# Gated linear attention: one shared score buffer for both directions, with the diagonal scaled on GpSimd

A Trainium2 kernel in raw Bass, reviewed for correctness before it was run.

## The reference

~~~python
import jax, jax.numpy as jnp
from jax import lax
import numpy as np
D_MODEL = 1024
BATCH = 1
SEQ = 128
DEPTH = 1
DEC_BATCH = 1
DEC_SEQ = 512
PAST_LEN = 128
GRID_W = 64
D_MIX = D_MODEL
GLA_HEADS = 4
GLA_WIDTH = D_MIX // 2
GLA_DV = GLA_WIDTH // GLA_HEADS
GLA_DK = GLA_DV // 2
GLA_LOWRANK = 16
GLA_GATE_NORM = 16.0
GLA_CHUNK = 64
SGU_WIDTH = D_MIX - GLA_WIDTH
SGU_GROUPS = 4
SGU_CH = SGU_WIDTH // SGU_GROUPS
SGU_CHUNK = 128
N_EXPERTS = 16
EC_CAPACITY_FACTOR = 2
D_EXPERT = 2048
EPS = 1e-6
QK_W = GLA_HEADS * GLA_DK
OFF_Q = 0
OFF_K = OFF_Q + QK_W
OFF_V = OFF_K + QK_W
OFF_G = OFF_V + GLA_WIDTH
OFF_AF = OFF_G + GLA_WIDTH
OFF_AB = OFF_AF + GLA_LOWRANK
OFF_U = OFF_AB + GLA_LOWRANK
OFF_SV = OFF_U + SGU_WIDTH
D_IN = OFF_SV + SGU_WIDTH
kernel_name = "hybrid_gla_sgu_ecmoe_diffusion_step"
def rmsnorm(x, w):
    xf = x.astype(jnp.float32)
    y = xf * lax.rsqrt(jnp.mean(xf * xf, axis=-1, keepdims=True) + EPS)
    return (y * w.astype(jnp.float32)).astype(x.dtype)
def grid_sincos(n_tokens, dtype):
    rows = n_tokens // GRID_W
    r = jnp.broadcast_to(jnp.arange(rows, dtype=jnp.float32)[:, None], (rows, GRID_W)).reshape(-1)
    col = jnp.broadcast_to(jnp.arange(GRID_W, dtype=jnp.float32)[None, :], (rows, GRID_W)).reshape(-1)
    nf = D_MODEL // 4
    omega = 1.0 / (10000.0 ** (jnp.arange(nf, dtype=jnp.float32) / nf))
    def emb(p):
        a = p[:, None] * omega[None, :]
        return jnp.concatenate([jnp.sin(a), jnp.cos(a)], axis=-1)
    return jnp.concatenate([emb(r), emb(col)], axis=-1).astype(dtype)
def gla_chunked(q, k, v, log_a, s0):
    b, T, H, DK = q.shape
    DV = v.shape[-1]
    n = T // GLA_CHUNK
    f32 = jnp.float32
    q = q.astype(f32).reshape(b, n, GLA_CHUNK, H, DK)
    k = k.astype(f32).reshape(b, n, GLA_CHUNK, H, DK)
    v32 = v.astype(f32).reshape(b, n, GLA_CHUNK, H, DV)
    cum = jnp.cumsum(log_a.astype(f32).reshape(b, n, GLA_CHUNK, H, DK), axis=2)
    qe = q * jnp.exp(cum)
    ke = k * jnp.exp(-cum)
    mask = jnp.tril(jnp.ones((GLA_CHUNK, GLA_CHUNK), dtype=bool))
    att = jnp.einsum('bnihd,bnjhd->bnhij', qe, ke)
    att = jnp.where(mask[None, None, None], att, 0.0)
    o_intra = jnp.einsum('bnhij,bnjhe->bnihe', att, v32)
    last = cum[:, :, -1]
    kd = k * jnp.exp(last[:, :, None] - cum)
    ds = jnp.einsum('bnjhd,bnjhe->bnhde', kd, v32)
    def step(S, inp):
        dec, d = inp
        return dec[..., None] * S + d, S
    s_fin, s_starts = lax.scan(step, s0.astype(f32),
                               (jnp.moveaxis(jnp.exp(last), 1, 0), jnp.moveaxis(ds, 1, 0)))
    o_inter = jnp.einsum('bnihd,nbhde->bnihe', qe, s_starts)
    out = (o_intra + o_inter).reshape(b, T, H, DV)
    return out.astype(v.dtype), s_fin.astype(v.dtype)
def sgu_chunked(u_in, v_in, norm_w, ws, bs):
    b, T, _ = u_in.shape
    u = jax.nn.gelu(u_in)
    v = rmsnorm(jax.nn.gelu(v_in).reshape(b, T, SGU_GROUPS, SGU_CH), norm_w.reshape(SGU_GROUPS, SGU_CH))
    v = v.reshape(b, T // SGU_CHUNK, SGU_CHUNK, SGU_GROUPS, SGU_CH)
    vm = jnp.einsum('gpq,bnqgc->bnpgc', ws, v) + bs.T[None, None, :, :, None]
    return u * vm.reshape(b, T, SGU_WIDTH)
def ec_moe(x, router_w, w1, w3, w2):
    b, T, D = x.shape
    N = b * T
    xf = x.reshape(N, D)
    probs = jax.nn.softmax(jnp.matmul(xf.astype(jnp.float32), router_w.astype(jnp.float32)), axis=-1)
    cap = EC_CAPACITY_FACTOR * N // N_EXPERTS
    gates, idx = lax.top_k(probs.T, cap)
    xe = xf[idx]
    h = jax.nn.silu(jnp.einsum('ecd,edf->ecf', xe, w1)) * jnp.einsum('ecd,edf->ecf', xe, w3)
    ye = jnp.einsum('ecf,efd->ecd', h, w2) * gates[..., None].astype(x.dtype)
    out = jnp.zeros_like(xf).at[idx.reshape(-1)].add(ye.reshape(-1, D))
    return out.reshape(b, T, D)
def trunk_layer(x, mod, s0_f, s0_b, norm1_w, w_in, wa2_f, ba_f, wa2_b, ba_b, gla_norm_w,
                sgu_norm_w, sgu_ws, sgu_bs, w_out, norm2_w, router_w, w1, w3, w2):
    b, T, _ = x.shape
    shift1, scale1, gate1, shift2, scale2, gate2 = jnp.split(mod[:, None, :].astype(x.dtype), 6, axis=-1)
    h = rmsnorm(x, norm1_w) * (1.0 + scale1) + shift1
    p = jnp.matmul(h, w_in)
    q = p[..., OFF_Q:OFF_Q + QK_W].reshape(b, T, GLA_HEADS, GLA_DK) * (GLA_DK ** -0.5)
    k = p[..., OFF_K:OFF_K + QK_W].reshape(b, T, GLA_HEADS, GLA_DK)
    v = p[..., OFF_V:OFF_V + GLA_WIDTH].reshape(b, T, GLA_HEADS, GLA_DV)
    g = p[..., OFF_G:OFF_G + GLA_WIDTH]
    la_f = jax.nn.log_sigmoid((jnp.matmul(p[..., OFF_AF:OFF_AF + GLA_LOWRANK], wa2_f) + ba_f).astype(jnp.float32)) / GLA_GATE_NORM
    la_b = jax.nn.log_sigmoid((jnp.matmul(p[..., OFF_AB:OFF_AB + GLA_LOWRANK], wa2_b) + ba_b).astype(jnp.float32)) / GLA_GATE_NORM
    la_f = la_f.reshape(b, T, GLA_HEADS, GLA_DK)
    la_b = la_b.reshape(b, T, GLA_HEADS, GLA_DK)
    o_f, s_f = gla_chunked(q, k, v, la_f, s0_f)
    o_b, s_b = gla_chunked(jnp.flip(q, 1), jnp.flip(k, 1), jnp.flip(v, 1), jnp.flip(la_b, 1), s0_b)
    o = rmsnorm(o_f + jnp.flip(o_b, 1), gla_norm_w).reshape(b, T, GLA_WIDTH) * jax.nn.silu(g)
    s = sgu_chunked(p[..., OFF_U:OFF_U + SGU_WIDTH], p[..., OFF_SV:OFF_SV + SGU_WIDTH], sgu_norm_w, sgu_ws, sgu_bs)
    x = x + gate1 * jnp.matmul(jnp.concatenate([o, s], axis=-1), w_out)
    h2 = rmsnorm(x, norm2_w) * (1.0 + scale2) + shift2
    x = x + gate2 * ec_moe(h2, router_w, w1, w3, w2)
    return x, s_f, s_b
def setup_inputs(seed: int = 0) -> dict:
    key = jax.random.key(seed)
    ks = jax.random.split(key, 32)
    f32 = jnp.float32
    nrm = lambda i, shape, s: jax.random.normal(ks[i], shape, f32) * s
    st_shape = (DEC_BATCH, DEPTH, GLA_HEADS, GLA_DK, GLA_DV)
    return {
        "x_prompt": nrm(0, (BATCH, SEQ, D_MODEL), 1.0),
        "x_sample": nrm(1, (DEC_BATCH, DEC_SEQ, D_MODEL), 1.0),
        "state_gla_fwd": nrm(2, st_shape, 0.5),
        "state_gla_bwd": nrm(3, st_shape, 0.5),
        "c": nrm(4, (DEC_BATCH, D_MODEL), 1.0),
        "c_ctx": nrm(5, (D_MODEL,), 1.0),
        "ada_w": nrm(6, (DEPTH, D_MODEL, 6 * D_MODEL), 0.5 * D_MODEL ** -0.5),
        "ada_b": nrm(7, (DEPTH, 6 * D_MODEL), 0.02),
        "norm1_w": 1.0 + nrm(8, (DEPTH, D_MODEL), 0.02),
        "w_in": nrm(9, (DEPTH, D_MODEL, D_IN), D_MODEL ** -0.5),
        "gla_wa2_f": nrm(10, (DEPTH, GLA_LOWRANK, QK_W), GLA_LOWRANK ** -0.5),
        "gla_ba_f": nrm(11, (DEPTH, QK_W), 0.1),
        "gla_wa2_b": nrm(12, (DEPTH, GLA_LOWRANK, QK_W), GLA_LOWRANK ** -0.5),
        "gla_ba_b": nrm(13, (DEPTH, QK_W), 0.1),
        "gla_norm_w": 1.0 + nrm(14, (DEPTH, GLA_DV), 0.02),
        "sgu_norm_w": 1.0 + nrm(15, (DEPTH, SGU_WIDTH), 0.02),
        "sgu_ws": nrm(16, (DEPTH, SGU_GROUPS, SGU_CHUNK, SGU_CHUNK), SGU_CHUNK ** -0.5),
        "sgu_bs": 1.0 + nrm(17, (DEPTH, SGU_GROUPS, SGU_CHUNK), 0.02),
        "w_out": nrm(18, (DEPTH, D_MIX, D_MODEL), D_MIX ** -0.5),
        "norm2_w": 1.0 + nrm(19, (DEPTH, D_MODEL), 0.02),
        "router_w": nrm(20, (DEPTH, D_MODEL, N_EXPERTS), D_MODEL ** -0.5),
        "exp_w1": nrm(21, (DEPTH, N_EXPERTS, D_MODEL, D_EXPERT), D_MODEL ** -0.5),
        "exp_w3": nrm(22, (DEPTH, N_EXPERTS, D_MODEL, D_EXPERT), D_MODEL ** -0.5),
        "exp_w2": nrm(23, (DEPTH, N_EXPERTS, D_EXPERT, D_MODEL), D_EXPERT ** -0.5),
        "final_norm_w": 1.0 + nrm(24, (D_MODEL,), 0.02),
    }
def reference(x_prompt, x_sample, state_gla_fwd, state_gla_bwd, c, c_ctx, ada_w, ada_b, norm1_w, w_in,
              gla_wa2_f, gla_ba_f, gla_wa2_b, gla_ba_b, gla_norm_w, sgu_norm_w, sgu_ws, sgu_bs, w_out,
              norm2_w, router_w, exp_w1, exp_w3, exp_w2, final_norm_w):
    def layer_params(l):
        return (norm1_w[l], w_in[l], gla_wa2_f[l], gla_ba_f[l], gla_wa2_b[l], gla_ba_b[l], gla_norm_w[l],
                sgu_norm_w[l], sgu_ws[l], sgu_bs[l], w_out[l], norm2_w[l], router_w[l],
                exp_w1[l], exp_w3[l], exp_w2[l])
    xp = x_prompt
    zero_state = jnp.zeros((xp.shape[0], GLA_HEADS, GLA_DK, GLA_DV), xp.dtype)
    ctx_f, ctx_b = [], []
    for l in range(DEPTH):
        mod_ctx = (jnp.matmul(jax.nn.silu(c_ctx), ada_w[l]) + ada_b[l])[None, :]
        xp, s_f, s_b = trunk_layer(xp, mod_ctx, zero_state, zero_state, *layer_params(l))
        ctx_f.append(s_f)
        ctx_b.append(s_b)
    y_prompt = rmsnorm(xp, final_norm_w)
    new_state_gla_fwd = jnp.stack(ctx_f, axis=1)
    new_state_gla_bwd = jnp.stack(ctx_b, axis=1)
    xs = x_sample + grid_sincos(x_sample.shape[1], x_sample.dtype)[None]
    for l in range(DEPTH):
        mod = jnp.matmul(jax.nn.silu(c), ada_w[l]) + ada_b[l]
        xs, _, _ = trunk_layer(xs, mod, state_gla_fwd[:, l], state_gla_bwd[:, l], *layer_params(l))
    y_sample = rmsnorm(xs, final_norm_w)
    return (y_prompt, y_sample, new_state_gla_fwd, new_state_gla_bwd)
_drawn_inputs = setup_inputs
def setup_inputs(seed=0):
    import zlib
    import numpy as np
    out = dict(_drawn_inputs(seed))
    spreads = {}
    factors = {'state_gla_fwd': 8.0,
     'state_gla_bwd': 8.0,
     'gla_norm_w': 8.0,
     'sgu_norm_w': 8.0,
     'sgu_bs': 8.0,
     'norm2_w': 8.0,
     'final_norm_w': 2.873}
    for name, (base, spread) in spreads.items():
        noise = np.random.default_rng([zlib.crc32(name.encode()), seed]).standard_normal(out[name].shape)
        drawn = base * np.exp(spread * noise) if base else spread * noise
        out[name] = __import__('jax').numpy.asarray(drawn.astype(out[name].dtype))
    for name, factor in factors.items():
        out[name] = (out[name] * factor).astype(out[name].dtype)
    return out
~~~

## The kernel before

This version passed the check below.

Parts that the change does not touch are left out, as marked.

~~~python
from contextlib import ExitStack
import numpy as np
import concourse.bass as bass
from concourse import mybir
ALU = mybir.AluOpType
ACT = mybir.ActivationFunctionType
F32 = mybir.dt.float32
I32 = mybir.dt.int32
U32 = mybir.dt.uint32
AX_X = mybir.AxisListType.X
P = 128
D = 1024
KT = D // P
SAMPLE, PROMPT = 512, 128
TILES = (SAMPLE + PROMPT) // P
ST = SAMPLE // P
TOK = SAMPLE + PROMPT
HEADS, DK, DV = 4, 64, 128
CH = 64
CHUNKS = TOK // CH
SCH = SAMPLE // CH
LOWRANK = 16
GATE_NORM = 16.0
GROUPS = 4
EXPERTS = 16
FE = 2048
CAP_S, CAP_P = 2 * SAMPLE // EXPERTS, 2 * PROMPT // EXPERTS
SLOTS = CAP_S + CAP_P
GRID_W = 64
EPS = 1e-6
LAST = EXPERTS - 1
COL_QK, COL_V, COL_G, COL_A, COL_U, COL_SV = 0, 512, 1024, 1536, 1568, 2080
BANKS = 8
ADA_ORDER = [0, 2, 1, 3] + list(range(4, 12))
CHUNK_F = 4096
RING = 6
TRUNK_RING = 3
V_ADAB, V_C, V_CCTX, V_N1, V_BS, V_BA, V_GLAW, V_ROWS = 0, 48, 56, 64, 72, 76, 80, 81
SHIFT1, SCALE1, GATE1, SHIFT2, SCALE2, GATE2 = 0, 8, 16, 24, 32, 40
def shape_constants():
    j = np.arange(P)[:, None]
    i = np.arange(P)[None, :]
    same = (j // CH) == (i // CH)
    ident = np.eye(P, dtype=np.float32)
    fwd = (same & (j <= i)).astype(np.float32)
    bwd = (same & (j >= i)).astype(np.float32)
    keep = np.broadcast_to((np.arange(TOK) % CH != 0).astype(np.float32), (P, TOK))
    table = np.concatenate([ident, fwd, bwd, keep], axis=1).astype(np.float32)
    nf = D // 4
    omega = (1.0 / (np.float32(10000.0) ** (np.arange(nf, dtype=np.float32) / np.float32(nf)))).astype(np.float32)
    def emb(n):
        a = np.arange(n, dtype=np.float32)[:, None] * omega[None, :]
        return np.concatenate([np.sin(a), np.cos(a)], axis=-1).astype(np.float32)
    return table, emb(SAMPLE // GRID_W), emb(GRID_W)
FIRST_KT, LATE_KT = (0, 1, 2, 3), (4, 5, 6, 7)
PLACED = {("out", ST, 0): 0, ("out", ST, 1): 1, ("pS",): 2, ("adaR", 11): 3, ("g2", 0): 4, ("g2", 2): 5, ("slotsS",): 7,
          ("adaT", 11): 6, ("g2", 1): 2, ("g2", 3): 3, ("XS", 0): 4, ("XS", 1): 7, ("hT", ST, 0): 5,
          ("hT", ST, 1): 6, ("logit", ST): 4, ("pP",): 7, ("slots",): 5, ("XP",): 6}
def job_numbers():
    names = [("posC",)] + [("posR", t) for t in range(ST)] + [("vec",)]
    names += [("adaR", 0)] + [("xT", k) for k in LATE_KT] + [("xTp", h) for h in range(2)]
    names += [("adaR", 2), ("adaT", 0)] + [("xT", k) for k in FIRST_KT] + [("adaT", 2)]
    names += [("qkS", m) for m in range(4)] + [("adaR", 1), ("adaT", 1), ("adaR", 3), ("adaT", 3)]
    names += [("qkP",), ("adaR", 4), ("wsT",)]
# ... lines 65 to 68 left out
    names += [("u", t) for t in range(TILES)]
    names += [(name, t) for t in range(2) for name in ("attF", "attB")] + [("g1", qd) for qd in range(4)]
    names += [("adaT", 6), ("adaR", 7)]
    names += [("sv", 0), ("sv", 1), ("mix", 0), ("o", 0)] + [(name, t - i) for t in range(2, TILES) for i, name in enumerate(("sv", "mix"))]
    names += [("adaT", 7), ("adaR", 8), ("adaR", 9), ("mix", ST)] + [("adaT", 8), ("adaT", 9), ("bias_two",), ("mT", 0, 0), ("mT", 0, 1), ("bias",)]
    for t in range(2, TILES + 1):
        if t < TILES:
            names += [("attF", t), ("attB", t)]
        names += [("o", t - 1), ("out", t - 2, 0)]
        names += [("adaR", 10)] * (t == 3) + [("adaT", 10)] * (t == 4)
# ... lines 79 to 88 left out
    for name in names:
        bank = PLACED.get(name)
        if bank is None:
            bank, turn = turn % BANKS, turn + 1
        numbers[name] = in_bank[bank] * BANKS + bank
        in_bank[bank] += 1
    return numbers, in_bank
JOB, TRUNK_IN_BANK = job_numbers()
ROLES = [["R1_0"], ["R3_0"], ["R1_1"], ["R3_1"], ["R1_2"], ["R3_2"], ["Y_A"], ["Y_B"]]
ROLE_BANK = {role: b for b, roles in enumerate(ROLES) for role in roles}
# ... lines 99 to 101 left out
OUT_ORDER = [ST] + list(range(ST))
PART = 32
PADDED = 3 * PART
PARTS = 3
EXPERT_CHUNKS = [(which, k2) for k2 in range(KT // 2) for which in range(2)]
ADA = [("ada", 512 * c) for c in range(12)]
EXTRA = ("first", "second")
TRUNK_CHUNKS = [(ADA[0], 0), (ADA[2], 1), (("in", COL_QK), 2), (ADA[1], "first"), (ADA[3], "second"), (ADA[4], 0), (("in", COL_V), 1),
                (ADA[5], 2), (("in", COL_G), 0), (ADA[6], 1), (("in", COL_U), 2), (ADA[7], 0), (("in", COL_SV), 1), (ADA[8], 2),
                (ADA[9], 0), (("out", 0), 1), (("out", 512), 2), (ADA[10], 0), (ADA[11], 0)]
CHUNK_OF = {c: n for n, (c, slot) in enumerate(TRUNK_CHUNKS)}
CHUNK_SLOT = [slot for c, slot in TRUNK_CHUNKS]
def loads_up_to(n):
    return CHUNK_SLOT[:n + 1].count(CHUNK_SLOT[n])
def chunk_before(slot, n):
    before = [i for i in range(n) if CHUNK_SLOT[i] == slot]
    return before[-1] if before else None
EXPERT_SLOT = [3, 4, 5, 0, 1, 2]
LOADS_BEFORE = [CHUNK_SLOT.count(s) for s in range(RING)]
EXPERT_LOADS = 12
def trunk_kernel(nc, x_prompt, x_sample, s0_f, s0_b, c, c_ctx, ada_w, ada_b, norm1_w, w_in, wa2_f, ba_f,
                 wa2_b, ba_b, gla_norm_w, sgu_norm_w, sgu_ws, sgu_bs, w_out, norm2_w, router_w, w1, w3, w2,
                 final_norm_w, table, pos_row, pos_col, y_prompt, y_sample, new_f, new_b):
    with ExitStack() as ctx:
        def sb(name, cols):
            return ctx.enter_context(nc.sbuf_tensor(name, [P, cols], F32))
        def sem(name):
            return ctx.enter_context(nc.semaphore(name))
        ring = sb("ring", RING * CHUNK_F)
        consts = sb("consts", 3 * P + TOK)
        ident = consts[:, 0:P]
        mask_f = consts[:, P:2 * P].bitcast(I32)
        mask_b = consts[:, 2 * P:3 * P].bitcast(I32)
        keep = consts[:, 3 * P:3 * P + TOK]
        vecs = sb("vecs", 96)
# ... lines 137 to 142 left out
        amp1 = sb("amp1", 2 * KT)[:].rearrange("p (k w) -> p k w", w=2)
        amp2 = sb("amp2", 2 * KT)[:].rearrange("p (k w) -> p k w", w=2)
        router = sb("router", KT * EXPERTS)[:].rearrange("p (k e) -> p k e", e=EXPERTS)
        bias_rows = sb("bias_rows", 2 * EXPERTS)[:].rearrange("p (w e) -> p w e", w=2)
        router_amp = sb("router_amp", 2 * KT * EXPERTS)[:].rearrange("p (w k e) -> p w k e", w=2, e=EXPERTS)
        x = sb("x", TILES * D)[:].rearrange("p (t d) -> p t d", t=TILES)
        feat = sb("feat", TILES * D)
        hT = feat[:].rearrange("p (k n) -> p k n", k=KT)
        xn2 = feat[:].rearrange("p (t d) -> p t d", t=TILES)
        probs = sb("probs", TILES * EXPERTS)[:].rearrange("p (t e) -> p t e", t=TILES)
        stats = sb("stats", 160)
        logits = sb("logits", TILES * EXPERTS)[:].rearrange("p (t e) -> p t e", t=TILES)
        chunk_decay = sb("chunk_decay", HEADS * CHUNKS)[:].rearrange("p (h n) -> p h n", h=HEADS)
        up = TRUNK_RING * CHUNK_F
        q = ring[:, up:up + 2560].rearrange("p (h n) -> p h n", h=HEADS)
        k = ring[:, up + 2560:up + 5120].rearrange("p (h n) -> p h n", h=HEADS)
        v = ring[:, up + 5120:up + 7680].rearrange("p (t n) -> p t n", t=TILES)
        g = ring[:, up + 7680:up + 10240].rearrange("p (t n) -> p t n", t=TILES)
        att = ring[:, up + 10240:up + 12288].rearrange("p (b d h n) -> p b d h n", b=2, d=2, h=HEADS)
        extra = {"first": ring[:, up + 4096:up + 8192], "second": ring[:, up + 8192:up + 12288]}
        pos_r = ring[0:SAMPLE // GRID_W, up:up + 512]
        pos_c = ring[0:GRID_W, up + 512:up + 1024]
        both = sb("both", 15872)
        z = both[:, 0:2560]
        cum = both[:, 2560:5120]
        rem = both[:, 5120:7680]
        states = both[:, 0:5120].rearrange("p (n h e) -> p n h e", n=CHUNKS, h=HEADS)
        xn = both[:, 0:5120].rearrange("p (t d) -> p t d", t=TILES)
        gate1_rows = both[:, 5120:7168].rearrange("p (w d) -> p w d", w=2)
        kd = both[:, 7680:10240].rearrange("p (t h d) -> p t h d", t=TILES, h=HEADS)
        a_up = both[:, 7680:8192].rearrange("p (h n) -> p h n", h=HEADS)
        aT = both[:, 8192:8832]
        w_a = both[:, 8832:9088].rearrange("p (k n) -> p k n", k=KT)
        vec_rows = both[:, 9088:9216]
        ws = both[:, 9216:9728].rearrange("p (g n) -> p g n", g=GROUPS)
        o_tok = both[:, 7680:8704].rearrange("p (b n) -> p b n", b=2)
        o_sq = both[:, 8704:9216]
# ... lines 180 to 224 left out
        psum = ctx.enter_context(nc.psum_tensor("psum", [P, BANKS, 512], F32))
        xn2_dram = nc.dram_tensor("xn2_dram", [TOK, D], F32, kind="Internal").ap()
        acc_dram = nc.dram_tensor("acc_dram", [TOK, D], F32, kind="Internal").ap()
# ... lines 228 to 251 left out
        xq_turned = sem("xq_turned")
        xe_ready = sem("xe_ready")
        vecs2_loaded = sem("vecs2_loaded")
        sel_ready = sem("sel_ready")
        slots_ready = sem("slots_ready")
        ident_loaded = sem("ident_loaded")
        consts_loaded = sem("consts_loaded")
        vecs_loaded = sem("vecs_loaded")
        ws_loaded = sem("ws_loaded")
        x_loaded = [sem(f"x_loaded{t}") for t in range(TILES)]
        pos_loaded = sem("pos_loaded")
        wa_zeroed = sem("wa_zeroed")
        wa_loaded = sem("wa_loaded")
        router_loaded = sem("router_loaded")
        sguw_loaded = sem("sguw_loaded")
        s0_loaded = sem("s0_loaded")
        final_loaded = sem("final_loaded")
        pool_zeroed = sem("pool_zeroed")
        vec_step = sem("vec_step")
        act_step = sem("act_step")
        vec_expert_step = sem("vec_expert_step")
        vec_final_step = sem("vec_final_step")
        silu_c_ready = sem("silu_c_ready")
        x_pos_ready = sem("x_pos_ready")
        x_squared = sem("x_squared")
        x_recip = sem("x_recip")
        x_rs = sem("x_rs")
        xn_ready = sem("xn_ready")
        mod_ready = sem("mod_ready")
        hs_act = sem("hs_act")
        hs_dve = sem("hs_dve")
        hp_act = sem("hp_act")
        hp_dve = sem("hp_dve")
        z_ln = sem("z_ln")
        cum_ready = sem("cum_ready")
        rem_ready = sem("rem_ready")
        exp_cum = sem("exp_cum")
# ... lines 289 to 344 left out
        def chunk(slot):
            return ring[:, slot * CHUNK_F:(slot + 1) * CHUNK_F]
        def wait_trunk_chunk(pe, n):
            slot = CHUNK_SLOT[n]
# ... lines 349 to 389 left out
        def _(sp):
# ... lines 391 to 397 left out
            for n, ((name, col), slot) in enumerate(TRUNK_CHUNKS):
# ... lines 399 to 401 left out
                if n == 5:
                    sp.dma_start(qk_slot[:, 4:8, :], qk_second).then_inc(slot_loaded[2], 16)
                if slot not in EXTRA and chunk_before(slot, n) is not None:
                    wait_trunk_chunk_read(sp, chunk_before(slot, n))
                src = {"ada": ada_k, "in": in_k, "out": out_k}[name][:, :, col:col + 512]
# ... lines 407 to 460 left out
            sp.wait_ge(last_saved, 32)
        @block.gpsimd
        def _(pool):
            nc.gpsimd.memset(silu_c, 0.0).then_inc(silu_c_zeroed, 1)
            nc.gpsimd.memset(a_up, 0.0).then_inc(wa_zeroed, 1)
            pool.wait_ge(wa_zeroed, 1)
            pool.wait_ge(mod_ready, 2)
            for gr in range(4):
                lo = gr * PART
                pool.dma_start(a_up[lo:lo + LOWRANK, :, 0:DK], wa2_f[0].rearrange("r (h n) -> r h n", n=DK)).then_inc(wa_loaded, 16)
                pool.dma_start(a_up[lo + LOWRANK:lo + 2 * LOWRANK, :, DK:P], wa2_b[0].rearrange("r (h n) -> r h n", n=DK))\
                    .then_inc(wa_loaded, 16)
            pool.dma_start(w_a, in_k[:, :, COL_A:COL_A + 2 * LOWRANK]).then_inc(wa_loaded, 16)
            pool.dma_start(router, router_w[0].rearrange("(p k) e -> p k e", k=KT)).then_inc(router_loaded, 16)
            for i, src in enumerate((norm2_w[0], ada_b[0, 128 * SHIFT2:128 * SHIFT2 + D], ada_b[0, 128 * SCALE2:128 * SCALE2 + D])):
                pool.dma_start(vecs2[:, i, :], src.rearrange("(p k) -> p k", k=KT)).then_inc(vecs2_loaded, 16)
            pool.dma_start(sgu_w, sgu_norm_w.to_broadcast([P, 512])).then_inc(sguw_loaded, 16)
            wait_filled(pool, JOB["adaR", 3])
            nc.gpsimd.memset(att, 0.0).then_inc(pool_zeroed, 1)
            def save_rows(t):
                pool.wait_ge(x1_ready, t + 1)
                pool.dma_start(acc_dram[t * P:(t + 1) * P, :], x[:, t, :]).then_inc(acc_saved, 16)
                pool.wait_ge(xn2_ready, t + 1)
                pool.dma_start(xn2_dram[t * P:(t + 1) * P, :], xn2[:, t, :]).then_inc(xn2_saved, 16)
            def gather(expert):
                for part in range(PARTS):
                    pool.indirect_dma_start(out=xq[:, part, :], out_offset=None, in_=xn2_dram.rearrange("t (a n) -> (t a) n", a=4),
                                            in_offset=bass.IndirectOffsetOnAxis(ap=slot_quarter[:, part, expert:expert + 1], axis=0))\
                        .then_inc(gathered, 16)
            for t in range(ST):
                save_rows(t)
            wait_filled(pool, JOB["slotsS",])
            nc.gpsimd.memset(xe[:, :, SLOTS:PADDED], 0.0).then_inc(xe_zeroed, 1)
            pool.wait_ge(xn2_saved, 16 * ST)
            pool.wait_ge(slots_ready, 1)
            pool.indirect_dma_start(out=xe_rows[0:CAP_S, :], out_offset=None, in_=xn2_dram[0:SAMPLE, :],
                                    in_offset=bass.IndirectOffsetOnAxis(ap=slot_first_s[0:CAP_S, 0:1], axis=0)).then_inc(gathered, 16)
            save_rows(ST)
            pool.dma_start(final_w, final_norm_w.rearrange("(a n) -> a n", a=1).to_broadcast([P, D])).then_inc(final_loaded, 16)
            pool.wait_ge(xn2_saved, 16 * TILES)
            pool.wait_ge(slots_ready, 2)
            pool.indirect_dma_start(out=xe_rows_p, out_offset=None, in_=xn2_dram,
                                    in_offset=bass.IndirectOffsetOnAxis(ap=slot_first_p[0:CAP_P, 0:1], axis=0)).then_inc(gathered_p, 16)
            gather(1)
            for expert in range(LAST):
                if expert + 2 < EXPERTS:
                    pool.wait_ge(xq_turned, expert + 1)
                    gather(expert + 2)
                wait_role_stored(pool, "Y_A", expert)
                pool.wait_ge(acc_saved, 16 * (TILES + expert))
                pool.indirect_dma_start(out=acc_dram, out_offset=bass.IndirectOffsetOnAxis(ap=slot_tok[0:SLOTS, expert:expert + 1], axis=0),
                                        in_=y[0:SLOTS, :], in_offset=None, compute_op=ALU.add).then_inc(acc_saved, 16)
            pool.wait_ge(acc_saved, 16 * (TILES + LAST))
            pool.indirect_dma_start(out=last_rows, out_offset=None, in_=acc_dram,
                                    in_offset=bass.IndirectOffsetOnAxis(ap=slot_tok[0:SLOTS, LAST:EXPERTS], axis=0))\
                .then_inc(last_loaded, 16)
            pool.wait_ge(y_saved, 16 * TILES)
            pool.wait_ge(last_scaled, 1)
            pool.indirect_dma_start(out=y_sample.rearrange("b n d -> (b n) d"),
                                    out_offset=bass.IndirectOffsetOnAxis(ap=slot_tok[0:CAP_S, LAST:EXPERTS], axis=0),
                                    in_=last_out[0:CAP_S, :], in_offset=None).then_inc(last_saved, 16)
            pool.wait_ge(last_moved, 1)
            pool.indirect_dma_start(out=y_prompt.rearrange("b n d -> (b n) d"),
                                    out_offset=bass.IndirectOffsetOnAxis(ap=slot_out_p[0:CAP_P, LAST:EXPERTS], axis=0),
                                    in_=last_out_p, in_offset=None).then_inc(last_saved, 16)
        @block.tensor
        def _(pe):
# ... lines 528 to 537 left out
            def ada_turn(c5):
# ... lines 539 to 541 left out
                for j in range(4):
                    mm = nc.tensor.transpose(bank(n)[:, j * P:(j + 1) * P], ada_rows_of(c5)[:, j * P:(j + 1) * P], ident)
                filled(mm, n)
            def ada_turn_by_row(c5):
# ... lines 546 to 551 left out
                for k8 in range(KT):
                    mm = nc.tensor.matmul(bank(n)[at:at + P // 2, 2 * k8:2 * k8 + 2], rows[:, k8, :], sel, start=True, stop=True)
                filled(mm, n)
            def project(name, col, tiles=range(TILES)):
                w = wait_trunk_chunk(pe, CHUNK_OF["in", col])
                for t in tiles:
# ... lines 558 to 562 left out
                    filled(mm, n)
            pe.wait_ge(ident_loaded, 16)
            pe.wait_ge(pos_loaded, 32)
            n = JOB["posC",]
            for half in range(2):
                mm = nc.tensor.matmul(bank(n)[GRID_W * half:GRID_W * (half + 1), :], ident[0:GRID_W, 0:GRID_W], pos_c, start=True, stop=True)
            filled(mm, n)
            for t in range(ST):
                n = JOB["posR", t]
                for half in range(2):
                    row = ident[0:SAMPLE // GRID_W, 2 * t + half:2 * t + half + 1].to_broadcast([SAMPLE // GRID_W, GRID_W])
                    mm = nc.tensor.matmul(bank(n)[GRID_W * half:GRID_W * (half + 1), :], row, pos_r, start=True, stop=True)
                filled(mm, n)
            pe.wait_ge(vecs_loaded, 16 * 8)
            n = JOB["vec",]
            filled(nc.tensor.transpose(bank(n)[:, 0:V_ROWS], vec_rows[0:V_ROWS, :], ident[0:V_ROWS, 0:V_ROWS]), n)
            pe.wait_ge(silu_c_ready, 1)
            ada_product(0)
            def turn_x(kt):
                n = JOB["xT", kt]
                wait_bank_free(pe, n)
                for t in range(ST):
                    mm = nc.tensor.transpose(bank(n)[:, t * P:(t + 1) * P], xn[:, t, kt * P:(kt + 1) * P], ident)
                filled(mm, n)
            pe.wait_ge(xn_ready, TILES)
            for kt in LATE_KT:
                turn_x(kt)
            for half in range(2):
                n = JOB["xTp", half]
                wait_bank_free(pe, n)
                for j in range(4):
                    kt = 4 * half + j
                    mm = nc.tensor.transpose(bank(n)[:, j * P:(j + 1) * P], xn[:, ST, kt * P:(kt + 1) * P], ident)
                filled(mm, n)
            ada_product(2)
# ... lines 598 to 644 left out
            for gr in range(GROUPS):
                mm = nc.tensor.transpose(bank(n)[:, gr * P:(gr + 1) * P], ws[:, gr, :], ident)
            filled(mm, n)
            pe.wait_ge(wa_loaded, 16 * 9)
# ... lines 649 to 659 left out
            for hd in range(HEADS):
                n = JOB["zS", hd]
                wait_bank_free(pe, n)
                filled(nc.tensor.matmul(bank(n), a_up[:, hd, :], aT[:, 0:SAMPLE], start=True, stop=True), n)
            n = JOB["zP",]
            wait_bank_free(pe, n)
            for hd in range(HEADS):
                mm = nc.tensor.matmul(bank(n)[:, hd * P:(hd + 1) * P], a_up[:, hd, :], aT[:, SAMPLE:TOK], start=True, stop=True)
            filled(mm, n)
            project("v", COL_V)
# ... lines 670 to 676 left out
            for t in range(TILES):
                n = JOB["kd", t]
                wait_bank_free(pe, n)
                for hd in range(HEADS):
                    mm = nc.tensor.transpose(bank(n)[:, hd * P:(hd + 1) * P], kdT[:, hd, t * P:(t + 1) * P], ident)
                filled(mm, n)
            for t in range(TILES):
# ... lines 684 to 688 left out
                for hd in range(HEADS):
                    for half, n in enumerate(jobs):
                        rows = slice(half * CH, (half + 1) * CH)
                        mm = nc.tensor.matmul(bank(n)[:, hd * P:(hd + 1) * P], kd[rows, t, hd, :],
                                              v[rows, t, hd * P:(hd + 1) * P], start=True, stop=True)
                        if hd == HEADS - 1:
                            filled(mm, n)
            def gate_rows(name, gate, quarters):
                for qd in quarters:
                    n = JOB[name, qd]
                    wait_bank_free(pe, n)
                    for j in range(4):
                        mm = nc.tensor.matmul(bank(n)[:, j * P:(j + 1) * P],
                                              mod[:, gate + 4 * (qd % 2) + j, qd // 2:qd // 2 + 1].to_broadcast([P, P]), ident,
                                              start=True, stop=True)
                    filled(mm, n)
            def attention(t):
                jobs = (JOB["attF", t], JOB["attB", t])
                for n in jobs:
                    wait_bank_free(pe, n)
                for hd in range(HEADS):
                    for d, n in enumerate(jobs):
                        mm = nc.tensor.matmul(bank(n)[:, hd * P:(hd + 1) * P], k[d * DK:(d + 1) * DK, hd, t * P:(t + 1) * P],
                                              q[d * DK:(d + 1) * DK, hd, t * P:(t + 1) * P], start=True, stop=True)
                        if hd == HEADS - 1:
                            filled(mm, n)
            def gla_out(t):
                n = JOB["o", t]
                wait_bank_free(pe, n)
                wait_stored(pe, JOB["attF", t])
                wait_stored(pe, JOB["attB", t])
                for hd in range(HEADS):
                    o = bank(n)[:, hd * P:(hd + 1) * P]
                    vh = v[:, t, hd * P:(hd + 1) * P]
                    nc.tensor.matmul(o, att[:, t % 2, 0, hd, :], vh, start=(hd == 0), stop=False, skip_group_check=True)
                    nc.tensor.matmul(o, att[:, t % 2, 1, hd, :], vh, start=False, stop=False, skip_group_check=True)
                for hd in range(HEADS):
                    o = bank(n)[:, hd * P:(hd + 1) * P]
                    for half in range(2):
                        ck = 2 * t + half
                        mm = nc.tensor.matmul(o[half * CH:(half + 1) * CH, :], q[:, hd, ck * CH:(ck + 1) * CH],
                                              states[:, ck, hd, :], start=False, stop=True, skip_group_check=True)
                filled(mm, n)
            def mix_channels(t):
                n = JOB["mix", t]
                pe.wait_ge(sgu_vn_ready, t + 1)
                wait_bank_free(pe, n)
                for gr in range(GROUPS):
                    mm = nc.tensor.matmul(bank(n)[:, gr * P:(gr + 1) * P], wsT[:, gr, :],
                                          s_vn(t)[:, gr * P:(gr + 1) * P], start=True, stop=True)
                filled(mm, n)
            project("u", COL_U)
            pe.wait_ge(qe_ready, 1)
            pe.wait_ge(ke_ready, 1)
# ... lines 743 to 762 left out
            def mix_turn(t):
                pe.wait_ge(o_ready, t + 1)
                pe.wait_ge(s_ready, t + 1)
                for half in range(2):
# ... lines 767 to 769 left out
                    for j in range(4):
                        mm = nc.tensor.transpose(bank(n)[:, j * P:(j + 1) * P], src[:, j * P:(j + 1) * P], ident)
                    filled(mm, n)
            def mix_out(t, half):
# ... lines 774 to 783 left out
            def route_turn(t):
                pe.wait_ge(x1_ready, t + 1)
                for half in range(2):
                    n = JOB["hT", t, half]
                    wait_bank_free(pe, n)
                    for j in range(4):
                        kt = 4 * half + j
                        mm = nc.tensor.transpose(bank(n)[:, j * P:(j + 1) * P], by_row(x[:, t, :])[:, kt, :], ident)
                    filled(mm, n)
            def route(t):
# ... lines 794 to 808 left out
            def route_bias():
# ... lines 810 to 812 left out
                for w in range(2):
                    mm = nc.tensor.matmul(bank(n)[:, w * EXPERTS:(w + 1) * EXPERTS], ident[0:2, w:w + 1].to_broadcast([2, P]), bias_two,
                                          start=True, stop=True)
                filled(mm, n)
            pe.wait_ge(mod_summed, 8)
# ... lines 818 to 844 left out
            for t in range(ST):
                mm = nc.tensor.transpose(bank(n)[0:EXPERTS, t * P:(t + 1) * P], probs[:, t, 0:EXPERTS], ident)
            filled(mm, n)
            mix_out(ST, 0)
# ... lines 849 to 883 left out
            def prompt_rows():
# ... lines 885 to 891 left out
                wait_stored(pe, n)
            def expert_products(expert, first=False, last=False):
                def up(which, part, kt, w):
                    role = f"{('R1', 'R3')[which]}_{part}"
                    if kt == 0:
# ... lines 897 to 970 left out
        def _(act):
            steps = [0]
            def link(ins):
                steps[0] += 1
                ins.then_inc(act_step, 1)
                act.wait_ge(act_step, steps[0])
            act.dma_start(ident, table[:, 0:P]).then_inc(ident_loaded, 16)
            for row, src in vec_sources:
                act.dma_start(vec_rows[row:row + src.shape[0], 0:src.shape[1]], src).then_inc(vecs_loaded, 16)
# ... lines 980 to 1206 left out
        def _(dve):
# ... lines 1208 to 1234 left out
            for t in (0, 1, 2, ST):
                nc.vector.tensor_scalar(xn[:, t, :], x[:, t, :], stats[:, 10 + t:11 + t], None, ALU.mult).then_inc(xn_ready, 1)
            def store_mod_by_row(first, end):
                dve.wait_ge(vecs2_loaded, 48)
                for c5 in range(first, end):
# ... lines 1240 to 1243 left out
                    stored(nc.vector.tensor_tensor(mod[half, base:base + KT, :], bank(n)[half, 0:2 * KT].rearrange("p (k c) -> p k c", k=KT),
                                                   vecs2[half, i, :, None].to_broadcast([P // 2, KT, 2]), ALU.add), n)
                    wait_stored(dve, n)
                    nc.vector.memset(stats[:, 158:159], 0.0).then_inc(mod_summed, 1)
                dve.wait_ge(mod_summed, end)
            def store_mod(first, end, wait=True):
                for c5 in range(first, end):
                    n = JOB["adaT", c5]
# ... lines 1252 to 1255 left out
                    wait_stored(dve, n)
                    nc.vector.tensor_tensor(dst, dst, vecs[:, V_ADAB + 4 * c5:V_ADAB + 4 * c5 + 4, None].to_broadcast([P, 4, 2]),
                                            ALU.add).then_inc(mod_summed, 1)
                if wait:
# ... lines 1260 to 1267 left out
            for first, four in ((0, FIRST_KT), (4, LATE_KT)):
                store_mod(first // 4, first // 4 + 1, wait=False)
                store_mod(first // 4 + 2, first // 4 + 3, wait=False)
                dve.wait_ge(mod_summed, 2 * (first // 4 + 1))
                ks = slice(first, first + 4)
                nc.vector.scalar_tensor_tensor(amp1[:, ks, :], mod[:, SCALE1 + first:SCALE1 + first + 4, :], 1.0,
                                               vecs[:, V_N1 + first:V_N1 + first + 4, None].to_broadcast([P, 4, 2]), ALU.add, ALU.mult)\
                    .then_inc(mod_ready, 1)
                dve.wait_ge(mod_ready, first // 4 + 1)
# ... lines 1277 to 1299 left out
            for hd in range(HEADS):
                n = JOB["zS", hd]
                wait_filled(dve, n)
                stored(nc.vector.tensor_scalar(z3[:, hd, 0:SAMPLE], bank(n), vecs[:, V_BA + hd:V_BA + hd + 1], None, ALU.add), n)
            n = JOB["zP",]
            wait_filled(dve, n)
            for hd in range(HEADS):
                ins = nc.vector.tensor_scalar(z3[:, hd, SAMPLE:TOK], bank(n)[:, hd * P:(hd + 1) * P],
                                              vecs[:, V_BA + hd:V_BA + hd + 1], None, ALU.add)
            stored(ins, n)
            dve.wait_ge(consts_loaded, 16)
# ... lines 1311 to 1319 left out
            link(nc.vector.tensor_copy(total, cum4[:, :, CH - 1]))
            tot_b = stats[:, 40:80, None].to_broadcast([P, HEADS * CHUNKS, CH])
            link(nc.vector.tensor_tensor(cum4[DK:P], tot_b[DK:P], cum4[DK:P], ALU.subtract))
            nc.vector.tensor_tensor(cum4[DK:P], cum4[DK:P], z4[DK:P], ALU.add).then_inc(cum_ready, 1)
# ... lines 1324 to 1334 left out
            nc.vector.tensor_tensor(k2, k2, cum, ALU.mult).then_inc(ke_ready, 1)
            dve.wait_ge(ident_loaded, 16)
            nc.vector.tensor_reduce(sel, ident.rearrange("p (q c) -> p c q", q=4)[:, 0:2, :], AX_X, ALU.add).then_inc(sel_ready, 1)
            store_mod(4, 6)
            dve.wait_ge(qe_ready, 1)
            dve.wait_ge(ke_ready, 1)
            link(nc.vector.memset(states[0:DK, SCH, :, :], 0.0))
            link(nc.vector.memset(states[DK:P, SCH + 1, :, :], 0.0))
            dve.wait_ge(s0_loaded, 32)
            dve.wait_ge(decay_ready, 1)
            for ck in range(CHUNKS):
                wait_stored(dve, JOB["ds", ck])
            def advance(rows, dst, src, ck):
                for hd in range(HEADS):
                    ins = nc.vector.scalar_tensor_tensor(dst[rows, hd, :], src[rows, hd, :], chunk_decay[rows, hd, ck:ck + 1],
                                                         dst[rows, hd, :], ALU.mult, ALU.add)
                return ins
            lower, upper = slice(0, DK), slice(DK, P)
            for i in range(SCH - 1):
                advance(lower, states[:, i + 1], states[:, i], i)
                link(advance(upper, states[:, SCH - 2 - i], states[:, SCH - 1 - i], SCH - 1 - i))
            advance(lower, fin, states[:, SCH + 1], SCH + 1)
            advance(upper, fin, states[:, SCH], SCH).then_inc(fin_ready, 1)
            def mask(t):
                for d, name, m in ((0, "attF", mask_f), (1, "attB", mask_b)):
                    n = JOB[name, t]
                    wait_filled(dve, n)
                    if t >= 2:
                        wait_filled(dve, JOB["o", t - 2])
                    stored(nc.vector.copy_predicated(att[:, t % 2, d, :, :], m[:, None, :].to_broadcast([P, HEADS, P]),
                                                     bank(n).rearrange("p (h n) -> p h n", h=HEADS)), n)
            def head_norm(t):
                ot, squares = o_rows(t), keep[:, 0:512] if t == 0 else o_sq
                wait_stored(dve, JOB["o", t])
                link(nc.vector.tensor_tensor(squares, ot, ot, ALU.mult))
                link(nc.vector.tensor_reduce(stats[:, 104:108], squares.rearrange("p (g n) -> p g n", g=HEADS), AX_X, ALU.add))
                mean_recip(stats[:, 104:108], stats[:, 104:108], DV, o_recip)
                dve.wait_ge(o_rs, t + 1)
                o3 = ot.rearrange("p (g n) -> p g n", g=HEADS)
                link(nc.vector.tensor_tensor(o3, o3, stats[:, 108:112, None].to_broadcast([P, HEADS, P]), ALU.mult))
                nc.vector.tensor_tensor(ot, ot, g[:, t, :], ALU.mult).then_inc(o_ready, 1)
            dve.wait_ge(pool_zeroed, 1)
            mask(0)
            mask(1)
            store_mod_by_row(6, 7)
            def mix_store(t):
                n = JOB["mix", t]
                wait_filled(dve, n)
# ... lines 1383 to 1391 left out
            for t in range(TILES):
# ... lines 1393 to 1398 left out
                sv3 = sv.rearrange("p (g n) -> p g n", g=GROUPS)
                nc.vector.tensor_tensor(sv3, sv3, stats[:, 84:88, None].to_broadcast([P, GROUPS, P]), ALU.mult)\
                    .then_inc(sgu_vn_ready, 1)
                if t >= 1:
# ... lines 1403 to 1408 left out
            def second_amps():
                link(nc.vector.scalar_tensor_tensor(amp2, mod[:, SCALE2:SCALE2 + KT, :], 1.0,
                                                    vecs2[:, 0, :, None].to_broadcast([P, KT, 2]), ALU.add, ALU.mult))
                dve.wait_ge(router_loaded, 16)
                for w in range(2):
                    ins = nc.vector.tensor_tensor(router_amp[:, w], router, amp2[:, :, w:w + 1].to_broadcast([P, KT, EXPERTS]), ALU.mult)
                ins.then_inc(router_amp_ready, 1)
            def residual(t, half):
# ... lines 1417 to 1466 left out
            def softmax(lo, hi):
# ... lines 1468 to 1470 left out
                link(nc.vector.tensor_reduce(top, part, AX_X, ALU.max))
                nc.vector.tensor_tensor(part, part, top[:, :, None].to_broadcast([P, n, EXPERTS]), ALU.subtract).then_inc(max_ready, 1)
                dve.wait_ge(exp_ready, 1 if lo == 0 else 2)
                total = stats[:, 120 + lo:120 + hi]
                link(nc.vector.tensor_reduce(total, part, AX_X, ALU.add))
                link(nc.vector.reciprocal(total, total))
                nc.vector.tensor_tensor(probs[:, lo:hi, 0:EXPERTS], part, total[:, :, None].to_broadcast([P, n, EXPERTS]), ALU.mult)\
                    .then_inc(probs_ready, 1)
            def top_start(name, work):
# ... lines 1480 to 1596 left out
            def expert_work(expert, last=False):
                expert_steps = [0]
                PER_EXPERT = 2
# ... lines 1600 to 1663 left out
_INS = ["x_prompt", "x_sample", "state_gla_fwd", "state_gla_bwd", "c", "c_ctx", "ada_w", "ada_b", "norm1_w", "w_in",
        "gla_wa2_f", "gla_ba_f", "gla_wa2_b", "gla_ba_b", "gla_norm_w", "sgu_norm_w", "sgu_ws", "sgu_bs", "w_out",
        "norm2_w", "router_w", "exp_w1", "exp_w3", "exp_w2", "final_norm_w"]
_OUTS = [(1, PROMPT, D), (1, SAMPLE, D), (1, 1, HEADS, DK, DV), (1, 1, HEADS, DK, DV)]
def kernel(**inputs):
# ... lines 1669 to 1676 left out
    for name, a in named:
        arrays[f"in_{name}_dram"] = a
        args.append(nc.dram_tensor(f"in_{name}_dram", a.shape, _mybir.dt.from_np(a.dtype), kind="ExternalInput").ap())
    for i, shape in enumerate(_OUTS):
        args.append(nc.dram_tensor(f"out_{i}_dram", shape, F32, kind="ExternalOutput").ap())
# ... lines 1682 to 1685 left out
~~~

## The change

The forward and backward intra-chunk scores multiply the same `v`, so they can share one transposed score matrix per head. Forward fills `j <= i`, backward fills `j > i`, and the diagonal, which is `q·k` in both directions, is doubled by a GpSimd multiply with `ident + 1`. This halves the score-by-value matmuls in `gla_out` from eight to four per tile and halves the `att` buffer. The GpSimd queue interleaves the new multiplies with its row saves so that neither holds up the other.

~~~diff
--- before.py
+++ after.py
@@ -42,9 +42,9 @@
     i = np.arange(P)[None, :]
     same = (j // CH) == (i // CH)
     ident = np.eye(P, dtype=np.float32)
     fwd = (same & (j <= i)).astype(np.float32)
-    bwd = (same & (j >= i)).astype(np.float32)
+    bwd = (same & (j > i)).astype(np.float32)
     keep = np.broadcast_to((np.arange(TOK) % CH != 0).astype(np.float32), (P, TOK))
     table = np.concatenate([ident, fwd, bwd, keep], axis=1).astype(np.float32)
     nf = D // 4
     omega = (1.0 / (np.float32(10000.0) ** (np.arange(nf, dtype=np.float32) / np.float32(nf)))).astype(np.float32)
@@ -157,9 +157,10 @@
         q = ring[:, up:up + 2560].rearrange("p (h n) -> p h n", h=HEADS)
         k = ring[:, up + 2560:up + 5120].rearrange("p (h n) -> p h n", h=HEADS)
         v = ring[:, up + 5120:up + 7680].rearrange("p (t n) -> p t n", t=TILES)
         g = ring[:, up + 7680:up + 10240].rearrange("p (t n) -> p t n", t=TILES)
-        att = ring[:, up + 10240:up + 12288].rearrange("p (b d h n) -> p b d h n", b=2, d=2, h=HEADS)
+        att = ring[:, up + 10240:up + 11264].rearrange("p (b h n) -> p b h n", b=2, h=HEADS)
+        twice_diag = ring[:, up + 11264:up + 11392]
         extra = {"first": ring[:, up + 4096:up + 8192], "second": ring[:, up + 8192:up + 12288]}
         pos_r = ring[0:SAMPLE // GRID_W, up:up + 512]
         pos_c = ring[0:GRID_W, up + 512:up + 1024]
         both = sb("both", 15872)
@@ -266,8 +267,10 @@
         sguw_loaded = sem("sguw_loaded")
         s0_loaded = sem("s0_loaded")
         final_loaded = sem("final_loaded")
         pool_zeroed = sem("pool_zeroed")
+        twice_diag_ready = sem("twice_diag_ready")
+        att_ready = sem("att_ready")
         vec_step = sem("vec_step")
         act_step = sem("act_step")
         vec_expert_step = sem("vec_expert_step")
         vec_final_step = sem("vec_final_step")
@@ -476,8 +479,16 @@
                 pool.dma_start(vecs2[:, i, :], src.rearrange("(p k) -> p k", k=KT)).then_inc(vecs2_loaded, 16)
             pool.dma_start(sgu_w, sgu_norm_w.to_broadcast([P, 512])).then_inc(sguw_loaded, 16)
             wait_filled(pool, JOB["adaR", 3])
             nc.gpsimd.memset(att, 0.0).then_inc(pool_zeroed, 1)
+            pool.wait_ge(ident_loaded, 16)
+            nc.gpsimd.tensor_scalar(twice_diag, ident, 1.0, None, ALU.add).then_inc(twice_diag_ready, 1)
+            pool.wait_ge(twice_diag_ready, 1)
+            def double_diagonal(t):
+                wait_stored(pool, JOB["attF", t])
+                wait_stored(pool, JOB["attB", t])
+                nc.gpsimd.tensor_tensor(att[:, t % 2, :, :], att[:, t % 2, :, :], twice_diag[:, None, :].to_broadcast([P, HEADS, P]), ALU.mult)\
+                    .then_inc(att_ready, 1)
             def save_rows(t):
                 pool.wait_ge(x1_ready, t + 1)
                 pool.dma_start(acc_dram[t * P:(t + 1) * P, :], x[:, t, :]).then_inc(acc_saved, 16)
                 pool.wait_ge(xn2_ready, t + 1)
@@ -486,10 +497,14 @@
                 for part in range(PARTS):
                     pool.indirect_dma_start(out=xq[:, part, :], out_offset=None, in_=xn2_dram.rearrange("t (a n) -> (t a) n", a=4),
                                             in_offset=bass.IndirectOffsetOnAxis(ap=slot_quarter[:, part, expert:expert + 1], axis=0))\
                         .then_inc(gathered, 16)
+            for t in range(3):
+                double_diagonal(t)
             for t in range(ST):
                 save_rows(t)
+                if t + 3 < TILES:
+                    double_diagonal(t + 3)
             wait_filled(pool, JOB["slotsS",])
             nc.gpsimd.memset(xe[:, :, SLOTS:PADDED], 0.0).then_inc(xe_zeroed, 1)
             pool.wait_ge(xn2_saved, 16 * ST)
             pool.wait_ge(slots_ready, 1)
@@ -714,15 +729,13 @@
                             filled(mm, n)
             def gla_out(t):
                 n = JOB["o", t]
                 wait_bank_free(pe, n)
-                wait_stored(pe, JOB["attF", t])
-                wait_stored(pe, JOB["attB", t])
+                pe.wait_ge(att_ready, t + 1)
                 for hd in range(HEADS):
                     o = bank(n)[:, hd * P:(hd + 1) * P]
                     vh = v[:, t, hd * P:(hd + 1) * P]
-                    nc.tensor.matmul(o, att[:, t % 2, 0, hd, :], vh, start=(hd == 0), stop=False, skip_group_check=True)
-                    nc.tensor.matmul(o, att[:, t % 2, 1, hd, :], vh, start=False, stop=False, skip_group_check=True)
+                    nc.tensor.matmul(o, att[:, t % 2, hd, :], vh, start=(hd == 0), stop=False, skip_group_check=True)
                 for hd in range(HEADS):
                     o = bank(n)[:, hd * P:(hd + 1) * P]
                     for half in range(2):
                         ck = 2 * t + half
@@ -1355,14 +1368,14 @@
                 link(advance(upper, states[:, SCH - 2 - i], states[:, SCH - 1 - i], SCH - 1 - i))
             advance(lower, fin, states[:, SCH + 1], SCH + 1)
             advance(upper, fin, states[:, SCH], SCH).then_inc(fin_ready, 1)
             def mask(t):
-                for d, name, m in ((0, "attF", mask_f), (1, "attB", mask_b)):
+                for name, m in (("attF", mask_f), ("attB", mask_b)):
                     n = JOB[name, t]
                     wait_filled(dve, n)
                     if t >= 2:
                         wait_filled(dve, JOB["o", t - 2])
-                    stored(nc.vector.copy_predicated(att[:, t % 2, d, :, :], m[:, None, :].to_broadcast([P, HEADS, P]),
+                    stored(nc.vector.copy_predicated(att[:, t % 2, :, :], m[:, None, :].to_broadcast([P, HEADS, P]),
                                                      bank(n).rearrange("p (h n) -> p h n", h=HEADS)), n)
             def head_norm(t):
                 ot, squares = o_rows(t), keep[:, 0:512] if t == 0 else o_sq
                 wait_stored(dve, JOB["o", t])
~~~

## The check

The check is the build for the chip, then a run in the instruction-level simulator with its race detector on. The run must end, and the outputs must be finite and agree with the reference within bounds. The ways it can end:

A. it passes
B. a data race: two accesses to the same memory (SBUF, PSUM or DRAM) that nothing orders, a PSUM bank conflict among them
C. a semaphore race: a wait that different increments can meet, or an increment or clear that is not ordered with a wait and can change what the wait sees
D. deadlock or hang: instructions wait on each other for ever, whether the build finds the cycle, the simulator stops, or the run times out
E. NaN or inf turns up in an output or on the way
F. wrong values: finite, but they differ from the reference by more than the check allows
G. a read of memory that was never written or still holds another tile's data, or an access out of bounds
H. the build refuses the kernel: no space, an operand or instruction that the hardware rules do not allow, or a check of the builder such as low-precision accumulation
I. the chip stops the program with an error

## The review, before the run

**Algebra.** `att` is stored as [j, i]. The old output was `(F·[j<=i] + B·[j>=i]).T @ v`. On the diagonal `exp(cum)·exp(-cum)` cancels in both directions, so F and B are both `q·k` up to rounding. Forward on `j <= i`, backward on `j > i`, then `* (1 + I)` gives the same sum. Entries outside the chunk are zeroed once, are never selected by a mask, and stay zero under the multiply. Each trip rewrites the diagonal before doubling it, so nothing compounds over the three uses of buffer 0.

**Memory.** `up` is 12288, so `att` is columns 22528–23552 and `twice_diag` is 23552–23680. Both lie inside the old `att` range and inside the "second" extra chunk. The Pool writes both after `wait_filled(pool, JOB["adaR", 3])`, so the chunk has been read. `ident_loaded` reaches 16 from one DMA, and the Pool waits for it. `twice_diag_ready` orders the Pool's own write and later read.

**Release of ring slot 5.** `double_diagonal(4)` finishes before `o(4)` can start on PE. Any slot-5 load ordered behind `o(4)` is therefore also behind the Pool's last read. The actual load wait is in omitted lines.

**PE.** `att_ready` gets five increments, and `pe.wait_ge(att_ready, t + 1)` uses 1 to 5. The removed stored-waits now arrive through the Pool. `start=(hd == 0)` clears the bank's bits, heads 1–3 overwrite their own columns, and the state products accumulate. This is the same pattern as before with one matmul fewer per head.

**Reuse across tiles.** `mask(t)` for `t >= 2` waits for `o(t-2)` to be filled. That job follows `double_diagonal(t-2)`, so PE reads and Pool read-writes of that buffer are both finished.

**Pool order and deadlock.** `double_diagonal(0..2)` need only masks 0–2, and `mask(2)` needs `o(0)`, which needs `att_ready` 1. `double_diagonal(3)` sits behind `save_rows(0)`, hence behind `x1_ready >= 1` and `xn2_ready >= 1`. `out(0, 0)` precedes `o(3)` in the job list, so this works if the second norm of tile 0 is issued before DVE blocks on `o(3)`. The same holds for tile 1 and `o(4)`. The omitted DVE loop decides it; the interleaving looks chosen to fit.

**DVE `mask`, the least trusted place.** Previously the two `copy_predicated` calls wrote `att[:, t % 2, 0]` and `att[:, t % 2, 1]`, which are disjoint. Now both write `att[:, t % 2, :, :]`, the same 512 columns on all 128 partitions.

Between the two calls stand `wait_filled(dve, JOB["attB", t])` and, from tile 2, a repeated wait on `o(t-2)`. Both are PE increments that do not depend on the first copy. PE can fill `attB` before DVE has begun the forward copy. The first copy's own increment, `stored` on the `attF` job, is waited for by the Pool, but not by DVE before the second copy. So nothing orders the completion of the first write before the second write, starting with tile 0.

The masks select disjoint elements, but the access patterns are identical. A predicated copy also preserves unselected destination elements, so it may count as a read of the destination too.

The Trainium skill's page "VectorE: DVE Perf Modes" says the drain between Vector operations is not a visibility fence and that a same-engine read-after-write needs a semaphore. It reports no write-after-write case. The rest of this kernel pays for such ordering: `link(...)` after dependent DVE steps, `wait_stored(dve, n)` before the in-place add in `store_mod`, and `dve.wait_ge(ke_ready, 1)` on DVE's own increment before `states` overwrites `cum`. The new pair has no equivalent. `wait_stored(dve, JOB["attF", t])` before the backward copy would supply it. If the detector accepts write-after-write in engine order, this place is harmless and the values are right.

**Other closed points.** The [P, 4, 128] broadcast multiply is elementwise per partition, in SBUF only. Two more semaphores should fit, though the total is not visible. No unwritten `att` byte is read, since the memset covers all 1024 columns.

Chances: A 0.31, B 0.52, C 0.02, D 0.07, E 0.01, F 0.03, G 0.01, H 0.03, I 0.00.

Forecast: B

## The result

The version failed with a data race.

~~~text
RaceCondition: Single-core race (core 0)
WRITE(ring) without proper synchronization with prior op WRITE(ring) which is DVE instruction #135, but this WRITE is only synchronized with DVE instructions through #126.
Prior Instruction I-3363 : DVE CopyPredicated wait:S[psum_filled0]>=10 out=[dt.float32@ring_set+22528:[[24576, 128], [1, 512]]] in=[dt.int32@consts_set+128:[[1024, 128], [0, 4], [1, 128]], dt.float32@psum_set:[[4096, 128], [1, 512]]]  update:S[psum_stored0]++1
Current Instruction I-3365 : DVE CopyPredicated wait:S[psum_filled1]>=10 out=[dt.float32@ring_set+22528:[[24576, 128], [1, 512]]] in=[dt.int32@consts_set+256:[[1024, 128], [0, 4], [1, 128]], dt.float32@psum_set+512:[[4096, 128], [1, 512]]]  update:S[psum_stored1]++1
~~~

## The repair

A later version passed the same check. Against the failing version:

~~~diff
--- before.py
+++ after.py
@@ -1366,19 +1366,21 @@
             for i in range(SCH - 1):
                 advance(lower, states[:, i + 1], states[:, i], i)
                 link(advance(upper, states[:, SCH - 2 - i], states[:, SCH - 1 - i], SCH - 1 - i))
             advance(lower, fin, states[:, SCH + 1], SCH + 1)
             advance(upper, fin, states[:, SCH], SCH).then_inc(fin_ready, 1)
             def mask(t):
                 for name, m in (("attF", mask_f), ("attB", mask_b)):
                     n = JOB[name, t]
                     wait_filled(dve, n)
-                    if t >= 2:
+                    if name == "attB":
+                        wait_stored(dve, JOB["attF", t])
+                    elif t >= 2:
                         wait_filled(dve, JOB["o", t - 2])
                     stored(nc.vector.copy_predicated(att[:, t % 2, :, :], m[:, None, :].to_broadcast([P, HEADS, P]),
                                                      bank(n).rearrange("p (h n) -> p h n", h=HEADS)), n)
             def head_norm(t):
                 ot, squares = o_rows(t), keep[:, 0:512] if t == 0 else o_sq
                 wait_stored(dve, JOB["o", t])
                 link(nc.vector.tensor_tensor(squares, ot, ot, ALU.mult))
                 link(nc.vector.tensor_reduce(stats[:, 104:108], squares.rearrange("p (g n) -> p g n", g=HEADS), AX_X, ALU.add))
                 mean_recip(stats[:, 104:108], stats[:, 104:108], DV, o_recip)
~~~

## Why

**The lines at fault.** The change made both directions share one score buffer. Before it, `mask` wrote `att[:, t % 2, d, :, :]`, so the forward and backward copies touched separate blocks of 512 columns. After it, both trips of `for name, m in (("attF", mask_f), ("attB", mask_b)):` write `att[:, t % 2, :, :]`. The waits in that loop stayed as they were.

**What stood between the two writes.** Before the backward copy, DVE runs `wait_filled(dve, n)` for the `attB` job and, for `t >= 2`, repeats `wait_filled(dve, JOB["o", t - 2])`. Both follow PE progress. In `attention(t)`, PE fills the two banks in one interleaved loop and calls `filled` for `attF` and then `attB` in the last head's trip. It needs nothing from the forward copy to do so.

The forward copy signals completion through `stored(..., n)` on its own bank. In the lines shown, Pool waits for that in `double_diagonal`, but DVE does not wait for it before the backward copy.

**How the message follows.** `up` is 3 × 4096 = 12288, so `att` starts at 12288 + 10240 = 22528. Both instructions print the same output, `ring_set+22528:[[24576, 128], [1, 512]]`, which is buffer 0 on all 128 partitions.

The prior instruction reads `consts_set+128`, which is `mask_f`, and waits on `psum_filled0`. The current one reads `consts_set+256`, which is `mask_b`, and waits on `psum_filled1`. The forward copy is DVE instruction #135. What the backward copy has waited for covers DVE only through #126, so the detector sees two unordered writes to identical bytes. Sharing the DVE queue did not count as order for this pair.

Buffer 0 means an even `t`. The message does not name the tile, but the counts fit tile 0: after the last `link` in the state loop come eight unlinked `fin` updates (two calls of `advance`, four heads each), which are #127 to #134 if the linked step is #126, and then the first forward copy, #135. The detector compares access patterns, so the fact that the masks select disjoint elements does not help.

**What the repair does.** The curing lines are `if name == "attB":` and `wait_stored(dve, JOB["attF", t])`. DVE now waits for the forward copy's completion increment before it issues the backward copy. This is real ordering on the producing instruction's own semaphore, so it is a cure and not a way round the check. It applies for every `t`, so it covers both buffers.

It adds no new cycle: the forward copy is earlier in DVE's program, and it needs only PE jobs that were already required.

Changing `if t >= 2` to `elif t >= 2` drops the repeated `o` wait on the `attB` trip. That does not cure anything and loses nothing, because DVE has already passed the same wait on the `attF` trip of the same tile.

The algebra, the masks, the doubled diagonal, `att_ready`, the Pool interleaving and the buffer reuse across tiles are untouched by the repair. The later version passed with them as they are.

**Not settled.** The failing run stopped at the race, so it does not show whether its output values would have been right. Nor does it show whether other tiles would have raised the same error.

## On a chip

Harm on a chip is not shown. The Trainium skill's page "VectorE: DVE Perf Modes" measures stale same-engine reads after writes without a semaphore, but gives no write-after-write case. The masks select disjoint elements, so damage would need the predicated copy to read unselected destination elements and write them back, and nothing shown says whether it does.

## The review in hindsight

The review was right, in both the letter and the place. The deciding step was to compare the access patterns before and after: "Now both write `att[:, t % 2, :, :]`, the same 512 columns on all 128 partitions." It then asked of each wait between the two calls which engine's progress it proves, and found only PE's. The tool's two identical output patterns, and the gap between #135 and #126, confirm that reading.

The fix it suggested, `wait_stored(dve, JOB["attF", t])` before the backward copy, is the line the repair added.

It left open whether the detector accepts two writes in engine order, and kept 0.31 for a pass. The run answers that it does not for these two DVE writes. Its findings on buffer reuse and `att_ready`, and its unproved guess that the Pool order fits the omitted DVE loop, agree with the later version passing with those parts unchanged.

## What to carry to other kernels

When a change merges two buffers into one, list every pair of writers that used to be disjoint and look for a wait on the first writer's completion before the second. The race detector did not take these two Vector instructions as ordered by their place in the queue, and a wait on another engine's progress helps only if that progress depends on the completion of the first write. Masks that select different elements do not make two predicated writes disjoint to the detector, which compares the access patterns.
